# A change to a kernel

A Trainium2 kernel in raw Bass. Each change is traced through the code before it is run; then its result is given, and at the end why.

## The inputs

From the reference program:

~~~python
D_MODEL = 1024
BATCH = 1
SEQ = 256
DEPTH = 2
GRID_W = 64
CTX_LEN = 256
EPS = 1e-6
ROPE_BASE = 10000.0
QBLOCK = 128
N_MOD = 6
MLA_HEADS = 4
MLA_Q_RANK = 256
MLA_KV_RANK = 128
MLA_NOPE = 64
MLA_ROPE = 32
MLA_V = 64
MLA_SCALE = (MLA_NOPE + MLA_ROPE) ** -0.5
SWA_HEADS = 4
SWA_KV_HEADS = 2
SWA_HEAD_DIM = 64
SWA_WINDOW = 128
SWA_SCALE = SWA_HEAD_DIM ** -0.5
DIFF_HEADS = 4
DIFF_QK = 32
DIFF_V = 64
DIFF_SCALE = DIFF_QK ** -0.5
POOL_WINDOWS = (2, 4, 8, 16)
POOL_GROUP = 64
MIX_A = MLA_HEADS * MLA_V
MIX_B = SWA_HEADS * SWA_HEAD_DIM
MIX_C = DIFF_HEADS * DIFF_V
MIX_D = len(POOL_WINDOWS) * POOL_GROUP
D_MIX = MIX_A + MIX_B + MIX_C + MIX_D
IN_SIZES = (MLA_Q_RANK, MLA_KV_RANK, MLA_ROPE,
            SWA_HEADS * SWA_HEAD_DIM, SWA_KV_HEADS * SWA_HEAD_DIM, SWA_KV_HEADS * SWA_HEAD_DIM,
            2 * DIFF_HEADS * DIFF_QK, 2 * DIFF_HEADS * DIFF_QK, DIFF_HEADS * DIFF_V,
            MIX_D)
D_IN = sum(IN_SIZES)
N_EXPERT_GROUPS = 4
D_EXPERT = 512
def setup_inputs(seed: int = 0) -> dict:
    key = jax.random.key(seed)
    ks = jax.random.split(key, 24)
    f32 = jnp.float32
    def nrm(k, shape, scale):
        return jax.random.normal(k, shape, f32) * scale
    return {
        "x": nrm(ks[0], (BATCH, SEQ, D_MODEL), 1.0),
        "c": nrm(ks[1], (BATCH, D_MODEL), 1.0),
        "ctx": nrm(ks[2], (BATCH, CTX_LEN, D_MODEL), 1.0),
        "c_ctx": nrm(ks[3], (D_MODEL,), 1.0),
        "ada_w": nrm(ks[4], (DEPTH, D_MODEL, N_MOD * D_MODEL), 0.5 * D_MODEL ** -0.5),
        "ada_b": nrm(ks[5], (DEPTH, N_MOD * D_MODEL), 0.02),
        "norm_g": 1.0 + nrm(ks[6], (DEPTH, 4, D_MODEL), 0.05),
        "w_in": nrm(ks[7], (DEPTH, D_MODEL, D_IN), D_MODEL ** -0.5),
        "mla_q_gain": 1.0 + nrm(ks[8], (DEPTH, MLA_Q_RANK), 0.05),
        "mla_kv_gain": 1.0 + nrm(ks[9], (DEPTH, MLA_KV_RANK), 0.05),
        "mla_w_uq": nrm(ks[10], (DEPTH, MLA_Q_RANK, MLA_HEADS * (MLA_NOPE + MLA_ROPE)), MLA_Q_RANK ** -0.5),
        "mla_w_ukv": nrm(ks[11], (DEPTH, MLA_KV_RANK, MLA_HEADS * (MLA_NOPE + MLA_V)), MLA_KV_RANK ** -0.5),
        "swa_sink": nrm(ks[12], (DEPTH, SWA_HEADS), 0.5),
        "diff_lambda": nrm(ks[13], (DEPTH, 4, DIFF_QK), 0.1),
        "diff_subln": 1.0 + nrm(ks[14], (DEPTH, DIFF_V), 0.05),
        "pool_w": nrm(ks[15], (DEPTH, len(POOL_WINDOWS), POOL_GROUP, POOL_GROUP), POOL_GROUP ** -0.5),
        "pool_scale": 1.0 + nrm(ks[16], (DEPTH, MIX_D), 0.1),
        "w_out": nrm(ks[17], (DEPTH, D_MIX, D_MODEL), D_MIX ** -0.5),
        "router_gw": nrm(ks[18], (DEPTH, D_MODEL, N_EXPERT_GROUPS), D_MODEL ** -0.5),
        "router_gb": nrm(ks[19], (DEPTH, N_EXPERT_GROUPS), 0.01),
        "router_ew": nrm(ks[20], (DEPTH, D_MODEL, N_EXPERTS), D_MODEL ** -0.5),
        "router_eb": nrm(ks[21], (DEPTH, N_EXPERTS), 0.01),
        "exp_w_gu": nrm(ks[22], (DEPTH, N_EXPERTS, D_MODEL, 2 * D_EXPERT), D_MODEL ** -0.5),
        "exp_w_down": nrm(ks[23], (DEPTH, N_EXPERTS, D_EXPERT, D_MODEL), D_EXPERT ** -0.5),
    }
def setup_inputs(seed=0):
    import zlib
    import numpy as np
    out = dict(_drawn_inputs(seed))
    spreads = {}
    factors = {'mla_kv_gain': 8.0,
     'swa_sink': 64.0,
     'router_gb': 3.499,
     'diff_subln': 5.161,
     'router_eb': 5.585}
    for name, (base, spread) in spreads.items():
        noise = np.random.default_rng([zlib.crc32(name.encode()), seed]).standard_normal(out[name].shape)
        drawn = base * np.exp(spread * noise) if base else spread * noise
        out[name] = jnp.asarray(drawn.astype(out[name].dtype))
    for name, factor in factors.items():
        out[name] = (out[name] * factor).astype(out[name].dtype)
    return out
~~~

## The kernel

This version passes the check below. Parts that the changes do not touch are left out, as marked.

~~~python
import concourse.bass as bass
from concourse import mybir
from contextlib import ExitStack
import numpy as np
F32 = mybir.dt.float32
BF16 = mybir.dt.bfloat16
I32 = mybir.dt.int32
ALU = mybir.AluOpType
ACT = mybir.ActivationFunctionType
AX = mybir.AxisListType
ds = bass.ds
P = 128
D = 1024
KD = D // P
SEQ = 256
NTOK = 512
DEPTH = 2
GRID_W = 64
# ... lines 19 to 27 left out
N_EXP, N_GRP, PER_GRP, F_EXP = 16, 4, 4, 512
BLK = 32
MORE = NTOK // BLK - 1
QUADS = P // BLK
MAXBLK = (2 * NTOK + N_EXP * (BLK - 1)) // BLK
# ... lines 33 to 39 left out
CST = {}
def constants():
# ... lines 42 to 56 left out
    def rope(dim, start, stop):
        rows = SEQ // GRID_W
# ... lines 59 to 88 left out
    put("place", np.tile(np.arange(P) % BLK, (P, 1)))
    put("quad", np.arange(P)[:, None] // BLK)
    for layer, tiles in ((0, 4), (1, 2)):
        put(f"token{layer}", QUADS * np.tile(np.arange(P)[:, None] + P * np.arange(tiles)[None], (1, 2)))
    put("first", np.tile(4.0 - np.arange(4), (P, 1)))
# ... lines 94 to 99 left out
class Marks:
# ... lines 101 to 103 left out
    def sem(self, name):
        if name not in self.sems:
            self.sems[name] = self.ctx.enter_context(self.nc.semaphore(name))
        return self.sems[name]
    def mark(self, family, *keys, by=1):
        self.count[family] = self.count.get(family, 0) + by
        for key in keys:
            assert key not in self.where, key
            self.where[key] = (family, self.count[family])
        return self.sem(family), by
    def name(self, family, key):
        self.where[key] = (family, self.count[family])
    def at(self, *key):
        if self.known is None:
            return self.sem("unknown"), 1
        family, n = self.known.where[key]
        return self.sem(family), n
    def bank(self, *job):
        return (self.known or self).bank_of.get(job, 0)
def hybrid_block(nc, A, out, known=None):
    ctx = ExitStack()
    with ctx:
        M = Marks(nc, ctx, known)
        mark, at, sem = M.mark, M.at, M.sem
        def sb(name, shape, dt=F32):
            return ctx.enter_context(nc.sbuf_tensor(name, shape, dt))
        def scratch(name, shape, dt=F32):
            return nc.dram_tensor(name, shape, dt, kind="Internal").ap()
        h_rows = [scratch(f"h_rows{L}", (NTOK if L == 0 else SEQ, D)) for L in range(DEPTH)]
        y_rows = scratch("y_rows", (BLK * (MAXBLK + 1), D))
        vec_out = [scratch(f"vec_out{L}", (8 * KD, P)) for L in range(DEPTH)]
# ... lines 135 to 152 stand in the diff
                               ("bq", 2 * NTOK, "p (h t) -> p h t", dict(h=2)), ("bk", NTOK, None, {}),
                               ("dq", 4 * NTOK, "p (j v t) -> p j v t", dict(j=2, v=2)),
# ... lines 155 to 194 stand in the diff
        ident16 = sb("ident16", [P, P], BF16)
        w_uq = sb("w_uq", [P, 2, 384])
        w_ukv = sb("w_ukv", [P, 512])
# ... lines 198 to 206 stand in the diff
        ada_bT = sb("ada_bT", [P, 96])
# ... lines 208 to 214 stand in the diff
        neg_sink = sb("neg_sink", [P, DEPTH * 4])
        dl = sb("dl", [P, DEPTH, 4, DIFF_QK])
        dlp = sb("dlp", [P, DEPTH, 2, DIFF_QK])
        dls = sb("dls", [P, DEPTH * 2])
        neg_lam = sb("neg_lam", [P, DEPTH])
        subln = sb("subln", [P, DEPTH, 64])
# ... lines 221 to 236 left out
        tabs = [sb(f"tab{L}", [P, 64], I32) for L in range(DEPTH)]
        T_NB, T_START, T_CUM, T_TOTAL = 0, 16, 32, 48
        psum = ctx.enter_context(nc.psum_tensor("psum", [P, 8, 512], F32))
# ... lines 240 to 247 left out
        def q_tokens(L):
            return NTOK if L == 0 else SEQ
        def streams_of(n):
            return [(lo, lo + SEQ) for lo in range(0, n, SEQ)]
        def tiles(L):
            return q_tokens(L) // P
        K_SOME, K_DIFF = (0, 1, 2, 3, 6, 7), (4, 5)
# ... lines 255 to 260 stand in the diff
            return 2 * (len(units(L)) // 3) + 4 * q + 3 + AHEAD + 2
        def merged_at(L):
            return {diff_out(L, q) + 3: q for q in range(tiles(L)) if diff_out(L, q) + 3 < len(units(L)) + AHEAD}
        def rows_at(L):
            return 2 * (len(units(L)) // 3) - 2
# ... lines 266 to 269 left out
        ROPES = [{"kr": (kr[64:96, 0:SEQ], "mla", 64, 96), "bk": (bks[L][:, 0:SEQ], "swa", 0, P)} for L in range(DEPTH)]
        for L in range(DEPTH):
# ... lines 272 to 277 left out
        items = [("ada", 0, i) for i in range(4)] + [("in", 0, i) for i in range(3)]
        items += [("ada", 0, 4), ("in", 0, 3)] + [("ada", 0, i) for i in range(5, 12)] + [("ada", 1, i) for i in range(12)]
        items += [("out", 0, i) for i in range(2)]
        n_stage0 = len(items)
        items += [("in", 1, i) for i in range(4)] + [("out", 1, i) for i in range(2)]
        item_no = {it: n for n, it in enumerate(items)}
        first_buffers = {("ada", 0, 0): 0, ("ada", 0, 1): 1, ("ada", 0, 2): 2, ("ada", 0, 3): 5}
        buffers, n = [], 0
        for it in items[:n_stage0]:
            if it[:2] == ("ada", 0) and it[2] < 7:
                buffers.append(first_buffers.get(it, 0))
# ... lines 289 to 295 stand in the diff
                r, kk = i // 4, i % 4
                return A["ada_w"][L].rearrange("(p k) n -> p k n", k=KD)[:, 2 * kk:2 * kk + 2, r * 2048:(r + 1) * 2048]
            if kind == "in":
                a, b = IN_CHUNKS[i]
                return A["w_in"][L].rearrange("(k p) n -> p k n", p=P)[:, :, a:b]
            return A["w_out"][L].rearrange("(k p) n -> p k n", p=P)[:, :, i * 512:(i + 1) * 512]
# ... lines 302 to 312 left out
        def _(pe):
# ... lines 314 to 325 left out
            def square_part(S, tag, k, count, src):
                if k == 0:
                    reuse(B_SUM, ("sum_read", tag))
                pe.wait_ge(*at("sq", tag, k))
                nc.tensor.matmul(psum[:, B_SUM, 0:src.shape[1]], ones[:, :], src, start=(k == 0), stop=(k == count - 1))\
                    .then_inc(*mark(S, ("sq_used", tag, k)))
            def ada_item(S, it):
                _, L, i = it
                pe.wait_ge(*at("staged", item_no[it]))
                r, kk = i // 4, i % 4
# ... lines 336 to 411 left out
            def latent_projections(L):
                S, nq = f"pe_lat{L}", q_tokens(L)
                pe.wait_ge(*at("const"))
                for name in ("kr", "bk", "bq0", "bq1"):
                    x, kind, lo, hi = ROPES[L][name]
# ... lines 417 to 441 left out
            def mix(L):
# ... lines 443 to 485 left out
                def values(u):
                    kind, qt, h = U[u]
                    n, k0 = (4, 0) if qt < 2 else (2, 2)
                    pe.wait_ge(*at("probT", L, u))
                    if qt == 0 and h == 0:
                        pe.wait_ge(*at("v", L, kind))
                    t = take("o", L, u, banks=spare(ring))
                    for i in range(n):
                        v = {"mla": vas[L][:, k0 + i, h * 64:h * 64 + 64], "diff": dvs[L][:, k0 + i, h * 64:h * 64 + 64],
                             "swa": bvs[L][:, k0 + i, (h // 2) * 64:(h // 2) * 64 + 64]}[kind]
                        mm = nc.tensor.matmul(t[:, 0:64], probT[u % 2][:, i, :], v, start=(i == 0), stop=(i == n - 1))
                    mm.then_inc(*mark(S, ("filled", "o", L, u)))
# ... lines 498 to 506 left out
                for i in range(len(U) + AHEAD + 1):
# ... lines 508 to 513 left out
                    if i in ROPED_LATE:
                        x, kind, lo, hi = ROPES[L][ROPED_LATE[i]]
# ... lines 516 to 610 left out
            def route(L):
                S, nt = f"pe_route{L}", q_tokens(L) // P
                pe.wait_ge(*at("chosen", L))
                t = take("rk", L)
                nc.tensor.matmul(t[:, 0:(nt + 1) * 16], C("before"), chosen[:, 4 - nt:5, :], start=True, stop=False)
# ... lines 616 to 626 left out
            def experts(L):
                for bank in (1, 3):
                    pe.wait_ge(*at(*last_read[bank]))
                gu_ps, y_ps = psum[:, 1, :], psum[:, 3, :]
                x_ready, act_ready, actT_ready = sem(f"x_ready{L}"), sem(f"act_ready{L}"), sem(f"actT_ready{L}")
                gu_done, y_done, y_copied = sem(f"gu_done{L}"), sem(f"y_done{L}"), sem(f"y_copied{L}")
                def gate_up(g, place, landed=None):
                    pe.wait_ge(act_ready, g + 1)
# ... lines 635 to 689 stand in the diff
                for tt in (2 * s, 2 * s + 1):
                    pe.wait_ge(*at("xs", L, tt))
                for kk in range(KD // 2):
                    t = take("yT", L, s, kk)
                    for i in range(2):
                        k = 2 * kk + i
# ... lines 696 to 698 left out
                    mm.then_inc(*mark(S, ("filled", "yT", L, s, kk)))
# ... lines 700 to 729 left out
        def read(eng, *job):
            eng.wait_ge(*at("filled", *job))
            return psum[:, M.bank(*job), :]
        @block.scalar
        def _(act):
# ... lines 735 to 741 left out
            def finish_rstd(S, tag, last, span, width, free, bank=B_SUM):
                lo, hi = span
# ... lines 744 to 769 left out
            def modulate_combined(L, s):
                S = f"act_mod{L}{s}"
                act.wait_ge(*at("amp", L, 0))
                for kk in range(KD // 2):
                    src = read(act, "yT", L, s, kk)
# ... lines 775 to 779 left out
            def copy(S, dst, job, n=NTOK, lo=0, hi=P, scale=1.0, keys=()):
                src = read(act, *job)[lo:hi, 0:n]
                a(dst, src, ACT.Copy, scale=scale).then_inc(*mark(S, ("read", *job), *keys))
            def project(L):
# ... lines 784 to 803 left out
                for j in range(2):
                    copy(S, dvs[L][:, 2 * j:2 * j + 2, :].rearrange("p t c -> p (t c)"), (f"dv{j}", L),
                         keys=[("v", L, "diff")] if j else [])
                for j in range(2):
# ... lines 808 to 811 left out
                    src = read(act, f"u{j}", L)
# ... lines 813 to 815 left out
            def latent_projections(L):
# ... lines 817 to 821 left out
                for j in range(2):
                    copy(S, vas[L][:, 2 * j:2 * j + 2, :].rearrange("p t c -> p (t c)"), ("va", L, j),
                         keys=[("v", L, "mla")] if j else [])
            def mix(L):
# ... lines 826 to 828 left out
                def softmax(u):
# ... lines 830 to 837 left out
                    for v in range(2 if kind == "diff" else 1):
                        if v == 1 and U[u - 1][0] == "diff":
                            act.wait_ge(*at("prob", L, u - 1))
                        a((prob[u % (AHEAD + 1)] if v == 0 else prob2)[:, 0:nk], read(act, "s", L, u, v)[:, 0:nk], ACT.Exp,
                          bias=s_[:, v:v + 1], accum_out=s_[:, 2 + v:3 + v])\
                            .then_inc(*mark(S, ("read", "s", L, u, v), *([("prob", L, u)] if kind != "diff" else [])))
# ... lines 844 to 846 left out
                def probs_out(u):
                    kind, qt, h = U[u]
                    n = 4 if qt < 2 else 2
                    src = read(act, "pT", L, u)
                    if u >= 2:
                        act.wait_ge(*at("filled", "o", L, u - 2))
                    a(probT[u % 2][:, 0:n, :], src[:, 0:n * P].rearrange("p (k q) -> p k q", k=n), ACT.Copy)\
                        .then_inc(*mark(S, ("read", "pT", L, u), ("probT", L, u)))
                def merge(kind):
# ... lines 856 to 869 stand in the diff
                    if i in merged_at(L):
                        merge_diff(L, merged_at(L)[i])
                    if i == 2 * per + AHEAD + 4:
                        for j in range(2):
                            src = read(act, "pool", L, j)
                            a(mixT[:, 6 + j, 0:nq], src[:, 0:nq], ACT.Copy, scale=vecT[:, 70 + 2 * L + j:71 + 2 * L + j])\
# ... lines 876 to 882 left out
            def merge_diff(L, q):
                src = read(act, "mT", L, "diff", q)[:, 0:2 * P].rearrange("p (j c) -> p j c", j=2)
                a(mixT[:, 4:6, q * P:(q + 1) * P], src, ACT.Copy).then_inc(*mark(f"act_mix{L}", ("read", "mT", L, "diff", q), ("mixT", L, q)))
            def project_out(L):
# ... lines 887 to 889 left out
                def x_half(tt):
                    def src(half):
# ... lines 892 to 894 left out
                def evict(tt):
                    src = read(act, "xt", L, tt, 0).rearrange("p (k t) -> p k t", k=4)
                    a(hT[:, 0:4, tt * P:(tt + 1) * P], src, ACT.Copy).then_inc(*mark(S, ("read", "xt", L, tt, 0), ("xT", L, tt, 0)))
# ... lines 898 to 911 left out
            def route(L):
                S, nt = f"act_route{L}", tiles(L)
# ... lines 914 to 917 left out
            def experts(L):
                gu_done, silu_ready = sem(f"gu_done{L}"), sem(f"silu_ready{L}")
                y_done, y_copied = sem(f"y_done{L}"), sem(f"y_copied{L}")
# ... lines 921 to 936 left out
                total = act.value_load(tabs[L][0:1, T_TOTAL:T_TOTAL + 1], min_val=N_EXP, max_val=MAXBLK)
# ... lines 938 to 948 left out
            def combine(L):
                S, nt = f"act_comb{L}", tiles(L)
# ... lines 951 to 966 left out
            with nc.allow_non_contiguous_dma(reason="small vectors"):
                act.dma_start(c_sb[:, 0, :], A["c"].rearrange("o (p k) -> p (o k)", p=P)).then_inc(*mark("dma_c", by=16))
                act.dma_start(c_sb[:, 1, :], A["c_ctx"].rearrange("(p k) -> p k", p=P)).then_inc(*mark("dma_c", ("c",), by=16))
                lo, hi = CST["soon"]
# ... lines 971 to 1035 left out
        def _(v):
            tt_, ts, stt = nc.vector.tensor_tensor, nc.vector.tensor_scalar, nc.vector.scalar_tensor_tensor
# ... lines 1038 to 1042 left out
                nc.vector.tensor_copy(ada_sb[:, :], psum[:, B_ADA, :]).then_inc(*mark(S, ("ada_sb", L, r)))
            def ada_columns(S, L, r):
                t = read(v, "adaT", L, r).rearrange("p (q g c) -> p q g c", q=4, g=4)
                for q in range(4):
                    dst = mod[L][:, r * 16:(r + 1) * 16, :].rearrange("p (g q) s -> p q g s", q=4)[:, q, :, :]
# ... lines 1048 to 1061 left out
            def rope(S, L, name):
                x, kind, lo, hi = ROPES[L][name]
# ... lines 1064 to 1091 left out
            def mix(L):
# ... lines 1093 to 1111 left out
                def weigh(u):
# ... lines 1113 to 1116 left out
                    if kind == "swa":
                        v.wait_ge(*at("sink", L, u))
                        tt_(s_[:, 2:3], s_[:, 2:3], s_[:, 4:5], ALU.add).then_inc(*mark(S, ("denom", L, u)))
                        v.wait_ge(*at("denom", L, u))
                    if kind == "diff":
# ... lines 1122 to 1125 left out
                        stt(prob[u % (AHEAD + 1)][:, 0:nk], prob2[:, 0:nk], s_[:, 6:7], prob[u % (AHEAD + 1)][:, 0:nk], ALU.mult, ALU.add)\
                            .then_inc(*mark(S, ("prob", L, u)))
                    nc.vector.reciprocal(s_[:, 7:8], s_[:, 2:3]).then_inc(*mark(S, ("rinv", L, u)))
                def outputs(u):
                    kind, qt, h = U[u]
                    o_ = om[KINDS.index(kind) % 2]
                    keys = [("om", L, kind)] if u % per == per - 1 and kind != "diff" else []
                    if kind == "diff" and u % per == 0:
                        v.wait_ge(*at("filled", "mT", L, "mla", 1))
                    t = read(v, "o", L, u)
                    v.wait_ge(*at("rinv", L, u))
                    ts(o_[:, qt, h * 64:h * 64 + 64], t[:, 0:64], st[:, u % 8, 7:8], None, ALU.mult)\
# ... lines 1138 to 1143 stand in the diff
                        weigh(i - 1)
                    if i >= AHEAD + 2:
                        outputs(i - AHEAD - 2)
                    for q in range(tiles(L)):
                        if i == diff_out(L, q):
# ... lines 1149 to 1159 stand in the diff
                        _, la, ia = ada[done]
                        if ia % 4 == 3:
                            ada_rows(S, la, ia // 4)
                        if ia % 4 == 1 and (la, ia) != (0, 5):
                            ada_columns(S, *((la, ia // 4 - 1) if ia // 4 else (la - 1, 2)))
                        done += 1
                    if ada and i == len(U) + 1:
                        assert done == len(ada)
                        ada_columns(S, 1, 2)
                diff_norm(L, tiles(L) - 1)
            def diff_sums(L, q):
# ... lines 1171 to 1175 left out
                tt_(tmp, o_, o_, ALU.mult).then_inc(*mark(S, ("osq", L, q)))
                v.wait_ge(*at("osq", L, q))
                red(dstat[:, q, 0:4], tmp.rearrange("p (h c) -> p h c", h=HEADS), AX.X, ALU.add).then_inc(*mark(S, ("dsum", L, q)))
            def diff_norm(L, q):
# ... lines 1180 to 1182 left out
                tt_(o_, o_, dstat[:, q, 8:12].unsqueeze(2).to_broadcast([P, HEADS, 64]), ALU.mult).then_inc(*mark(S, ("on", L, q)))
                v.wait_ge(*at("on", L, q))
                tt_(o_, o_, subln[:, L, :].unsqueeze(1).to_broadcast([P, HEADS, 64]), ALU.mult).then_inc(*mark(S, ("om", L, "diff", q)))
            def add_out(L):
                S, n = f"v_out{L}", tiles(L)
                def update(tt):
                    v.wait_ge(*at("gate1_row", L, tt // 2))
                    v.wait_ge(*at(("o", L, tt), "rstd"))
                    if tt >= 2:
                        v.wait_ge(*at("h_tile", L, tt - 2))
                    for half in range(2):
# ... lines 1194 to 1198 left out
                        tt_(x_tok[:, tt, c], x_tok[:, tt, c], t, ALU.add).then_inc(*mark(S, ("x", L, 1, tt, half)))
                def evict(tt):
                    src = read(v, "xt", L, tt, 1).rearrange("p (k t) -> p k t", k=4)
                    nc.vector.tensor_copy(hT[:, 4:8, tt * P:(tt + 1) * P], src).then_inc(*mark(S, ("read", "xt", L, tt, 1), ("xT", L, tt, 1)))
# ... lines 1203 to 1222 left out
            def route(L):
                S, nt = f"v_route{L}", q_tokens(L) // P
# ... lines 1225 to 1233 left out
                first = C("first").unsqueeze(1).to_broadcast([P, nt, 4])
# ... lines 1235 to 1386 left out
            nc.vector.tensor_copy(ada_bT[:, :], t[:, P:P + 96]).then_inc(*mark(S0, ("read", "vec")))
# ... lines 1388 to 1407 left out
        def _(g_):
            gt = nc.gpsimd.tensor_tensor
            def cosines(L):
                S = f"g_rope{L}"
                order = ["kr", "bk", "bq0", "bq1", "qa0", "qa1", "qa2", "qa3", "dq0", "dk0", "dq1", "dk1"]
                for n, name in enumerate(order):
                    x, kind, lo, hi = ROPES[L][name]
# ... lines 1415 to 1444 left out
            def vectors(L):
                S = f"g_vec{L}"
                g_.wait_ge(*at("amp", L, 2))
                if L:
                    g_.wait_ge(*at("filled", "rowT", L - 1))
                nc.gpsimd.tensor_copy(row_src[:, 0:48].rearrange("p (i s k) -> p i s k", i=3, s=2),
                                      amp[L][:, 1:4, :, :].rearrange("p i k s -> p i s k"))
                nc.gpsimd.tensor_copy(row_src[:, 48:64].rearrange("p (s k) -> p s k", s=2),
                                      mod[L][:, 24:32, :].rearrange("p k s -> p s k")).then_inc(*mark(S, ("row_src", L)))
                g_.wait_ge(*at("small_w", L))
                if L:
                    g_.wait_ge(*at("filled", "lg", L - 1, tiles(L - 1) - 1))
# ... lines 1457 to 1460 left out
                g_.wait_ge(*at("row_sb", L))
                g_.dma_start(vec_out[L], row_sb[0:64, :]).then_inc(*mark(f"dma_vec_out{L}", ("vec_out", L), by=16))
                g_.wait_ge(*at("vec_out", L))
            def vector_row(L, which, s, dst, key):
                src = vec_out[L].rearrange("(j k) p -> j (k p)", k=KD)[2 * which + s]
                g_.dma_start(dst, src.partition_broadcast(P)).then_inc(*mark(f"dma_{key}{L}{s}", (key, L, s), by=16))
            def route(L):
                S, nt = f"g_route{L}", tiles(L)
# ... lines 1469 to 1474 left out
                for tt in range(nt):
                    g_.wait_ge(*at("h_scaled", L, tt))
                    if tt == 1 and nt > 2:
                        vector_row(L, ROW_GATE1, 1, gate1_row, "gate1_row")
                        vector_row(L, ROW_AMP2, 1, amp2_row, "amp2_row")
                    if tt:
                        g_.wait_ge(*at("h_stored", L, tt - 1))
                    g_.wait_ge(*at("shift2_row", L, tt // 2))
                    dst = h_out.rearrange("p (a k r) -> p k a r", a=QUADS, k=KD)
                    gt(dst, h_scaled[tt % 2].rearrange("p (k a r) -> p k a r", k=KD, a=QUADS),
                       shift2_row.rearrange("p (k a r) -> p k a r", k=KD, a=QUADS), ALU.add).then_inc(*mark(S, ("h_tile", L, tt)))
                    g_.wait_ge(*at("h_tile", L, tt))
# ... lines 1487 to 1494 stand in the diff
                g_.wait_ge(*at("slots", L))
                for tt in range(tiles(L)):
                    g_.wait_ge(*at("h_stored", L, tt))
                def gather(g, par):
                    nc.gpsimd.tensor_copy(slot_col[:, par:par + 1], slots[:, ds(g, 1)]).then_inc(col_ready, 1)
                    g_.wait_ge(col_ready, g + 1)
                    g_.sem_inc(sem("hold"), 1)
                    g_.indirect_dma_start(xg[par], None, h_parts, bass.IndirectOffsetOnAxis(ap=slot_col[:, par:par + 1], axis=0))\
                        .then_inc(sem(f"gathered{par}{L}"), 16)
# ... lines 1504 to 1506 left out
                total = g_.value_load(tabs[L][0:1, T_TOTAL:T_TOTAL + 1], min_val=N_EXP, max_val=MAXBLK)
                pairs = (total + 1) >> 1
                with g_.Fori(0, pairs) as pair:
                    for par in range(2):
                        g_.wait_ge(x_ready, pair * 2 + (par + 1))
                        g_.sem_inc(sem("hold"), 1)
# ... lines 1513 to 1518 stand in the diff
                g_.wait_ge(*at("banks_out", L))
                for tt in range(q_tokens(L) // P):
                    for which, dst in ((0, ya[tt]), (1, yb[tt])):
                        g_.indirect_dma_start(dst, None, y_rows,
                                              bass.IndirectOffsetOnAxis(ap=spos[:, which * (q_tokens(L) // P) + tt:which * (q_tokens(L) // P) + tt + 1], axis=0))\
                            .then_inc(*mark(f"dma_y{L}{tt}{which}", ("yb" if which else "ya", L, tt), by=16))
            g_.wait_ge(*at("staged", item_no[("in", 0, 3)]))
            lo, hi = CST["zeros"]
            for half in range(2):
                g_.dma_start(y_rows.rearrange("(p n) (h d) -> p n h d", p=P, h=2)[:, :, half, :],
                             A["constants"][:, lo:hi].unsqueeze(1).to_broadcast([P, y_rows.shape[0] // P, D // 2]))\
                    .then_inc(*mark("dma_y_zero", ("y_zero", half), by=16))
# ... lines 1531 to 1535 left out
                vectors(L)
                route(L)
                experts(L)
        @block.sync
        def _(sp):
# ... lines 1541 to 1577 stand in the diff
                sp.wait_ge(*at("filled", "pool", L, 1))
                for piece in PIECES:
                    load_piece(L, 0, 0, piece)
                for n in (hi - 2, hi - 1):
                    sp.wait_ge(*at("used", n))
# ... lines 1583 to 1604 stand in the diff
            sp.wait_ge(sem("dma_out"), 32)
        return M
_INS = ['x', 'c', 'ctx', 'c_ctx', 'ada_w', 'ada_b', 'norm_g', 'w_in', 'mla_q_gain', 'mla_kv_gain', 'mla_w_uq',
        'mla_w_ukv', 'swa_sink', 'diff_lambda', 'diff_subln', 'pool_w', 'pool_scale', 'w_out', 'router_gw',
        'router_gb', 'router_ew', 'router_eb', 'exp_w_gu', 'exp_w_down']
# ... lines 1610 to 1626 left out
~~~

## The check

Each version is built for the chip and then run in the instruction-level simulator with its race detector on. The run must end, and the outputs must be finite and agree with the reference within bounds. A version can fail by a data race, a semaphore race, a deadlock, NaN or inf, wrong values, a read of memory that it has not written, or a refusal by the build. The simulator fills memory that was never written with NaN and refuses most reads of bytes that still belong to an earlier tile.

## Change 1, to the kernel above

~~~diff
--- before.py
+++ after.py
@@ -135,18 +135,21 @@
         ROW_GATE1, ROW_AMP2, ROW_GATE3, ROW_SHIFT2 = range(4)
         EXP_W = 12 * D
         W = [sb(f"weights{i}", [P, EXP_W]) for i in range(2)]
-        w_gu = [W[i][:, 0:8 * D].rearrange("p (k c b j r) -> p k j c b r", k=KD, c=2, b=4, j=QUADS) for i in range(2)]
-        w_gu_in = [W[i][:, 0:8 * D].rearrange("p (k n) -> p k n", k=KD) for i in range(2)]
-        w_dn = [W[i][:, 8 * D:12 * D].rearrange("p (k n) -> p k n", k=4) for i in range(2)]
         stage = [W[i // 3][:, i % 3 * 4 * D:(i % 3 + 1) * 4 * D] for i in range(6)]
         x_tok = sb("x_tok", [P, 4, D])
         hT = sb("hT", [P, KD, NTOK])
         R1 = sb("R1", [P, 4 * D])
         rows = R1[:, :].rearrange("p (t d) -> p t d", t=4)
         mixT = hT
+        spare_w = sb("spare_w", [P, 4 * D])
         def part(region, lo, n, s=None, **kw):
             a = region[:, lo:lo + n]
             return a.rearrange(s, **kw) if s else a
+        PIECES = ("lo", "hi", "dn")
+        pieces = [{name: part(W[i], n * 4 * D, 4 * D) for n, name in enumerate(PIECES)} for i in range(2)]
+        pieces.append({"lo": hT[:, :, :].rearrange("p k t -> p (k t)"), "hi": R1[:, :], "dn": spare_w[:, :]})
+        w_gu = [[w[name].rearrange("p (k c b j r) -> p k j c b r", k=4, c=2, b=4, j=QUADS) for name in PIECES[0:2]] for w in pieces]
+        w_dn = [w["dn"].rearrange("p (k n) -> p k n", k=4) for w in pieces]
         places = {}
         o = 0
         for name, n, s, kw in (("qa", 4 * NTOK, "p (h t) -> p h t", dict(h=4)), ("ka", 4 * NTOK, "p (h t) -> p h t", dict(h=4)),
@@ -155,40 +158,40 @@
                                ("dk", 2 * NTOK, "p (h t) -> p h t", dict(h=2)), ("va", 4 * 256, "p (t c) -> p t c", dict(t=4)),
                                ("bv", 4 * P, "p (t c) -> p t c", dict(t=4)), ("dv", 4 * 256, "p (t c) -> p t c", dict(t=4)),
                                ("dg", 2 * NTOK, "p (j t) -> p j t", dict(j=2))):
-            places[name] = [part(W[L % 2], o, n, s, **kw) for L in range(DEPTH)]
+            places[name] = [part(W[0], o, n, s, **kw) for L in range(DEPTH)]
             o += n
         assert o <= EXP_W
         qas, kas, bqs, bks, dqs, dks, vas, bvs, dvs, dgs = places.values()
-        prob = [part(R1, i * NTOK, NTOK) for i in range(3)] + [sb("prob3", [P, NTOK])]
+        prob = [part(R1, i * NTOK, NTOK) for i in range(3)] + [part(spare_w, 0, NTOK)]
         prob2 = part(R1, 3 * NTOK, NTOK)
         probT = [part(R1, (4 + i) * NTOK, NTOK, "p (k q) -> p k q", k=4) for i in range(2)]
         rope_c = [part(R1, 6 * NTOK + i * SEQ, SEQ) for i in range(2)]
         rope_s = [part(R1, 7 * NTOK + i * SEQ, SEQ) for i in range(2)]
-        xg = [part(R1, i * 256, 256) for i in range(2)]
-        xgT = part(R1, 2 * 256, KD * BLK, "p (k s) -> p k s", k=KD)
         h_scaled = [part(R1, i * D, D) for i in range(2)]
         amp2_row, gate1_row = part(R1, 2 * D, D), part(R1, 3 * D, D)
-        gate3_row = [part(R1, (2 + s) * D, D) for s in range(2)]
-        ya = [part(W[1], 2 * i * D, D) for i in range(4)]
-        yb = [part(W[1], (2 * i + 1) * D, D) for i in range(4)]
+        gate3_row = [part(W[0], s * D, D) for s in range(2)]
+        ya = [part(R1 if i < 2 else spare_w, i % 2 * 2 * D, D) for i in range(4)]
+        yb = [part(R1 if i < 2 else spare_w, (i % 2 * 2 + 1) * D, D) for i in range(4)]
         lat = sb("lat", [P, 4 * NTOK])
         cq = part(lat, 0, 2 * NTOK, "p (j t) -> p j t", j=2)
         ckv = part(lat, 2 * NTOK, NTOK)
         kr = part(lat, 3 * NTOK, NTOK)
-        w_dn_ahead = [hT[:, 2 * k:2 * k + 2, :].rearrange("p k t -> p (k t)") for k in range(4)]
         y_sb = [part(lat, i * 256, 256) for i in range(2)]
         silu_g, act_rows = (part(lat, 512 + i * P, P) for i in range(2))
         actT = part(lat, 768, P, "p (b s) -> p b s", b=4)
+        xg = [part(lat, 896 + i * 256, 256) for i in range(2)]
+        xgT = part(lat, 896 + 2 * 256, KD * BLK, "p (k s) -> p k s", k=KD)
         om = [part(lat, i * 4 * 256, 4 * 256, "p (q c) -> p q c", q=4) for i in range(2)]
         PADW = 288
         up = [sb(f"up{j}", [P, 2, PADW]) for j in range(2)]
-        pab = sb("pab", [P, 4 * PADW])
-        pa, pb = (part(pab, i * 2 * PADW, 2 * PADW, "p (j t) -> p j t", j=2) for i in range(2))
-        h_out = part(pab, 0, D)
-        sqs = sb("sqs", [P, 2 * NTOK])
-        sq = [part(sqs, i * NTOK, NTOK) for i in range(2)]
-        shift2_row = sqs[:, :]
-        rstd = sb("rstd", [P, NTOK])
+        pab = part(spare_w, NTOK, 4 * PADW)
+        pa, pb = (part(spare_w, NTOK + i * 2 * PADW, 2 * PADW, "p (j t) -> p j t", j=2) for i in range(2))
+        h_out = pab[:, 0:D]
+        o = NTOK + 4 * PADW
+        sq = [part(spare_w, o + i * NTOK, NTOK) for i in range(2)]
+        shift2_row = part(spare_w, o, 2 * NTOK)
+        rstd = part(spare_w, o + 2 * NTOK, NTOK)
+        ada_sb = part(spare_w, o + 3 * NTOK, NTOK)
         cst = sb("cst", [P, CST["loaded"][1]])
         ones = sb("ones", [P, P])
         band = sb("band", [P, 2 * SEQ], BF16)
@@ -198,9 +201,10 @@
         w_rt = sb("w_rt", [P, KD, 20])
         w_pool = sb("w_pool", [P, 2, P])
         w_rta = sb("w_rta", [P, 2, KD, 20])
-        w_rtb = sb("w_rtb", [P, KD, 2, 20])
+        w_rtb = spare_w[:, o + 4 * NTOK:o + 4 * NTOK + KD * 40].rearrange("p (k s c) -> p k s c", k=KD, s=2)
         rt_c = sb("rt_c", [P, 2, 20])
-        row_src = sb("row_src", [P, 64])
+        row_src = part(spare_w, o + 4 * NTOK + KD * 40, 64)
+        assert o + 4 * NTOK + KD * 40 + 64 <= 4 * D
         row_sb = sb("row_sb", [P, P])
         vec_rows, bias_rows = (part(lat, D + i * P, P) for i in range(2))
         vecT = sb("vecT", [P, 74])
@@ -208,7 +212,6 @@
         c_sb = sb("c_sb", [P, 2, KD])
         c_t = sb("c_t", [P, 2, KD])
         silu_c = sb("silu_c", [P, KD, 32])
-        ada_sb = sb("ada_sb", [P, 512])
         mod = [sb(f"mod{L}", [P, 48, 2]) for L in range(DEPTH)]
         amp = [sb(f"amp{L}", [P, 4, KD, 2]) for L in range(DEPTH)]
         rt_b = sb("rt_b", [P, DEPTH, 20])
@@ -255,6 +258,8 @@
         AHEAD = 3
         ROPED_LATE = {3: "dq0", 4: "dk0", 5: "dq1", 6: "dk1"}
         KINDS = ("mla", "swa", "diff")
+        def uses(place):
+            return len(range(place, N_EXP, 3))
         def units(L):
             return [(kind, qt, h) for kind in KINDS for qt in range(q_tokens(L) // P) for h in range(HEADS)]
         def diff_out(L, q):
@@ -289,7 +294,7 @@
             else:
                 buffers.append(3 + n % 3)
                 n += 1
-        buffers += [n % 3 for n in range(len(items) - n_stage0)]
+        buffers += [3 + n % 3 for n in range(len(items) - n_stage0)]
         def stage_source(it):
             kind, L, i = it
             if kind == "ada":
@@ -635,55 +640,48 @@
                     pe.sem_inc(sem("pe_hold"), 1)
                     pe.wait_ge(x_ready, g + 1)
                     for k in range(KD):
+                        w = w_gu[place][k // 4]
                         if landed is not None and k % 4 == 0:
                             pe.wait_ge(sem(f"w_{('lo', 'hi')[k // 4]}{place}"), landed)
                             pe.sem_inc(sem("pe_hold"), 1)
                         for j in range(QUADS):
-                            mm = nc.tensor.matmul(gu_ps[BLK * j:BLK * j + BLK, 0:256], xgT[:, k, :], w_gu[place][:, k, j, :, :, :],
+                            mm = nc.tensor.matmul(gu_ps[BLK * j:BLK * j + BLK, 0:256], xgT[:, k, :], w[:, k % 4, j, :, :, :],
                                                   start=(k == 0), stop=(k == KD - 1), skip_group_check=True)
                         if k == KD // 2 - 1:
                             mm.then_inc(sem(f"lo_done{L}"), 1)
                     mm.then_inc(gu_done, 1)
-                def down(g, w):
+                def down(g, place):
                     pe.wait_ge(y_copied, g + 1)
                     pe.sem_inc(sem("pe_hold"), 1)
                     pe.wait_ge(actT_ready, g + 1)
                     for b in range(4):
                         for j in range(QUADS):
-                            mm = nc.tensor.matmul(y_ps[BLK * j:BLK * j + BLK, 0:256], actT[:, b, :], w[b][:, j * 256:(j + 1) * 256],
+                            mm = nc.tensor.matmul(y_ps[BLK * j:BLK * j + BLK, 0:256], actT[:, b, :], w_dn[place][:, b, j * 256:(j + 1) * 256],
                                                   start=(b == 0), stop=(b == 3), skip_group_check=True)
                     mm.then_inc(y_done, 1)
                 pe.wait_ge(*at("tab", L))
-                down_of = [[w_dn[p][:, kk, :] for kk in range(4)] for p in range(2)]
-                def expert(pair, par, w, w_last):
-                    place = (par + L) % 2
-                    n_blocks = pe.value_load(tabs[L][0:1, ds(pair * 2 + (T_NB + par), 1)], min_val=1, max_val=MORE + 1)
-                    start = pe.value_load(tabs[L][0:1, ds(pair * 2 + (T_START + par), 1)], min_val=0, max_val=MAXBLK)
-                    landed = (pair + (L * (N_EXP // 2) + 1)) * 16
+                def expert(triple, place, first=False):
+                    before = L * uses(place)
+                    n_blocks = pe.value_load(tabs[L][0:1, ds(triple * 3 + (T_NB + place), 1)], min_val=1, max_val=MORE + 1)
+                    start = pe.value_load(tabs[L][0:1, ds(triple * 3 + (T_START + place), 1)], min_val=0, max_val=MAXBLK)
+                    landed = (triple + (before + 1)) * 16
                     gate_up(start, place, landed)
-                    if w_last is not None:
-                        down(start - 1, w_last)
-                    if w is w_dn_ahead:
-                        pe.wait_ge(*at("ahead", L))
-                    else:
-                        before = L * (N_EXP // 2 - (1 if par else 0))
-                        own = pair if par == 0 and not (isinstance(pair, int) and pair == 0) else pair + 1
-                        pe.wait_ge(sem(f"w_dn{place}"), (own + before) * 16)
+                    if not first:
+                        down(start - 1, (place + 2) % 3)
+                    pe.wait_ge(sem(f"w_dn{place}"), landed)
                     pe.sem_inc(sem("pe_hold"), 1)
                     with pe.If(n_blocks > 1):
                         with pe.Fori(start + 1, start + n_blocks) as g:
                             gate_up(g, place)
-                            down(g - 1, w)
-                even, odd = down_of[L % 2], down_of[1 - L % 2]
-                expert(0, 0, even, None)
-                expert(0, 1, odd, even)
-                expert(1, 0, w_dn_ahead, odd)
-                expert(1, 1, odd, w_dn_ahead)
-                with pe.Fori(2, N_EXP // 2) as pair:
-                    expert(pair, 0, even, odd)
-                    expert(pair, 1, odd, even)
+                            down(g - 1, place)
+                for place in range(3):
+                    expert(0, place, first=(place == 0))
+                with pe.Fori(1, N_EXP // 3) as triple:
+                    for place in range(3):
+                        expert(triple, place)
+                expert(N_EXP // 3, 0)
                 total = pe.value_load(tabs[L][0:1, T_TOTAL:T_TOTAL + 1], min_val=N_EXP, max_val=MAXBLK)
-                down(total - 1, odd)
+                down(total - 1, 0)
                 pe.wait_ge(y_done, total)
                 pe.sem_inc(gu_done, 1)
             def turn_combined(S, L, s):
@@ -856,14 +854,14 @@
                     for j in range(2):
                         copy(S, mixT[:, 2 * KINDS.index(kind) + j, 0:nq], ("mT", L, kind, j), nq)
                 for i in range(len(U) + AHEAD):
+                    if i == rows_at(L) + 1:
+                        copy(S, row_sb[0:64, :], ("rowT", L), P, hi=64, keys=[("row_sb", L)])
                     if i < len(U):
                         softmax(i)
                     if i >= AHEAD:
                         probs_out(i - AHEAD)
                     if i in (per + AHEAD + 4, 2 * per + AHEAD + 4):
                         merge(KINDS[(i - AHEAD - 4) // per - 1])
-                    if i == rows_at(L) + 1:
-                        copy(S, row_sb[0:64, :], ("rowT", L), P, hi=64, keys=[("row_sb", L)])
                     for q in range(tiles(L)):
                         if i == diff_out(L, q) + 1:
                             diff_rstd(L, q)
@@ -1138,6 +1136,11 @@
                         .then_inc(*mark(S, ("read", "o", L, u), *keys))
                 done = 0
                 for i in range(len(U) + AHEAD + 2):
+                    if i == rows_at(L) + 1:
+                        t = read(v, "rt_c", L)[:, 0:40].rearrange("p (s c) -> p s c", s=2)
+                        v.wait_ge(*at("rows", L))
+                        tt_(rt_c[:, :, :], t, rt_b[:, L, :].unsqueeze(1).to_broadcast([P, 2, 20]), ALU.add)\
+                            .then_inc(*mark(S, ("read", "rt_c", L)))
                     if i < len(U):
                         maxima(i)
                     if 1 <= i < len(U) + 1:
@@ -1149,11 +1152,6 @@
                             diff_sums(L, q)
                         if i == diff_out(L, q) + 2:
                             diff_norm(L, q)
-                    if i == rows_at(L) + 2:
-                        t = read(v, "rt_c", L)[:, 0:40].rearrange("p (s c) -> p s c", s=2)
-                        v.wait_ge(*at("rows", L))
-                        tt_(rt_c[:, :, :], t, rt_b[:, L, :].unsqueeze(1).to_broadcast([P, 2, 20]), ALU.add)\
-                            .then_inc(*mark(S, ("read", "rt_c", L)))
                     if i in ROPED_LATE:
                         rope_late(S, L, ROPED_LATE[i])
                     while done < len(ada) and done * len(U) <= (i - 1) * len(ada):
@@ -1487,8 +1485,6 @@
                     g_.dma_start(h_rows[L][tt * P:(tt + 1) * P, :], h_out).then_inc(*mark(f"dma_h{L}{tt}", ("h_stored", L, tt), by=16))
                     if tt == 1 and nt > 2:
                         vector_row(L, ROW_SHIFT2, 1, shift2_row, "shift2_row")
-                for s in range(nt // 2):
-                    vector_row(L, ROW_GATE3, s, gate3_row[s], "gate3_row")
             def experts(L):
                 x_ready, col_ready = sem(f"x_ready{L}"), sem(f"col_ready{L}")
                 h_parts = h_rows[L].rearrange("t (a c) -> (t a) c", a=QUADS)
@@ -1513,6 +1509,10 @@
                         gather(pair * 2 + (par + 2), par)
                 for par in range(2):
                     g_.wait_ge(sem(f"gathered{par}{L}"), pairs * 16 + 16)
+                g_.wait_ge(sem(f"lo_done{L}"), total)
+                g_.sem_inc(sem("hold"), 1)
+                for s in range(tiles(L) // 2):
+                    vector_row(L, ROW_GATE3, s, gate3_row[s], "gate3_row")
                 for par in range(2):
                     g_.wait_ge(sem(f"y_stored{par}{L}"), ((total + (1 - par)) >> 1) * (16 * QUADS) + 16 * QUADS)
                 g_.sem_inc(sem("hold"), 1)
@@ -1541,37 +1541,32 @@
             def load(n):
                 it = items[n]
                 buf = buffers[n]
-                if buf in buffers[:n] and n != n_stage0 + buf:
+                if buf in buffers[:n] and n != n_stage0 + buf - 3:
                     last = max(i for i in range(n) if buffers[i] == buf)
                     sp.wait_ge(*at("used", last))
                 dst = staged(it) if it[0] != "ada" else stage[buf].rearrange("p (k c) -> p k c", k=2)
                 sp.dma_start(dst, stage_source(it)).then_inc(*mark(f"dma_stage{buf}", ("staged", n), by=16))
-            PIECES = {"lo": "lo_done", "hi": "gu_done", "dn": "y_done"}
-            def load_piece(L, e, par, piece):
+            DONE = {"lo": "lo_done", "hi": "gu_done", "dn": "y_done"}
+            def load_piece(L, e, place, piece):
                 gu = A["exp_w_gu"][L].rearrange("e (k p) n -> e p k n", p=P)
                 dn = A["exp_w_down"][L].rearrange("e (k p) n -> e p k n", p=P)
                 def pick(x):
                     return x[e] if isinstance(e, int) else x[ds(e, 1), :, :, :].squeeze(0)
-                place = (par + L) % 2
-                if piece == "lo":
-                    sp.dma_start(w_gu_in[place][:, 0:4, :], pick(gu)[:, 0:4, :]).then_inc(sem(f"w_lo{place}"), 16)
-                elif piece == "hi":
-                    sp.dma_start(w_gu_in[place][:, 4:8, :], pick(gu)[:, 4:8, :]).then_inc(sem(f"w_hi{place}"), 16)
-                else:
-                    sp.dma_start(w_dn[place], pick(dn)).then_inc(sem(f"w_dn{place}"), 16)
+                dst = pieces[place][piece].rearrange("p (k n) -> p k n", k=4)
+                src = {"lo": pick(gu)[:, 0:4, :], "hi": pick(gu)[:, 4:8, :], "dn": pick(dn)}[piece]
+                sp.dma_start(dst, src).then_inc(sem(f"w_{piece}{place}"), 16)
             sp.dma_start(x_tok[:, 0:2, :], A["x"][0].rearrange("(t p) d -> p t d", p=P)).then_inc(*mark("dma_x0", ("x_rows", 0), by=16))
             sp.dma_start(x_tok[:, 2:4, :], A["ctx"][0].rearrange("(t p) d -> p t d", p=P)).then_inc(*mark("dma_x1", ("x_rows", 1), by=16))
             load(0)
             for L in range(DEPTH):
                 lo, hi = (1, n_stage0) if L == 0 else (n_stage0, len(items))
                 if L:
-                    cum = sp.value_load(tabs[L - 1][0:1, T_CUM + N_EXP - 2:T_CUM + N_EXP - 1], min_val=1, max_val=MAXBLK)
-                    for n, done in enumerate(("lo_done", "gu_done")):
+                    cum = sp.value_load(tabs[L - 1][0:1, T_CUM + N_EXP - 3:T_CUM + N_EXP - 2], min_val=1, max_val=MAXBLK)
+                    for n, done in enumerate(DONE.values()):
                         sp.wait_ge(sem(f"{done}{L - 1}"), cum)
                         sp.sem_inc(sem("sp_hold"), 1)
                         load(lo + n)
-                    lo += 2
-                    sp.wait_ge(*at("yb", L - 1, q_tokens(L - 1) // P - 1))
+                    lo += 3
                 for n in range(lo, hi):
                     load(n)
                 sp.wait_ge(*at("filled", "o", L, len(units(L)) - 1))
@@ -1583,22 +1578,21 @@
                 for piece in PIECES:
                     load_piece(L, 1, 1, piece)
                 sp.wait_ge(*at("filled", "lg", L, tiles(L) - 1))
-                dn = A["exp_w_down"][L, 2].rearrange("(k p) n -> p k n", p=P)
-                for k in range(4):
-                    sp.dma_start(w_dn_ahead[k], dn[:, k, :]).then_inc(*mark(f"dma_ahead{L}", *([("ahead", L)] if k == 3 else []), by=16))
+                load_piece(L, 2, 2, "lo")
+                for tt in range(tiles(L)):
+                    sp.wait_ge(*at("h_stored", L, tt))
+                load_piece(L, 2, 2, "hi")
+                load_piece(L, 2, 2, "dn")
                 sp.wait_ge(*at("tab", L))
-                def next_expert(pair, par):
-                    cum = sp.value_load(tabs[L][0:1, ds(pair * 2 + (T_CUM - 2 + par), 1)], min_val=1, max_val=MAXBLK)
-                    for piece, done in PIECES.items():
-                        if piece == "dn" and isinstance(pair, int) and par == 0:
-                            break
+                def next_expert(triple, place):
+                    cum = sp.value_load(tabs[L][0:1, ds(triple * 3 + (T_CUM - 3 + place), 1)], min_val=1, max_val=MAXBLK)
+                    for piece, done in DONE.items():
                         sp.wait_ge(sem(f"{done}{L}"), cum)
-                        load_piece(L, pair * 2 + par, par, piece)
-                next_expert(1, 0)
-                next_expert(1, 1)
-                with sp.Fori(2, N_EXP // 2) as pair:
-                    next_expert(pair, 0)
-                    next_expert(pair, 1)
+                        load_piece(L, triple * 3 + place, place, piece)
+                with sp.Fori(1, N_EXP // 3) as triple:
+                    for place in range(3):
+                        next_expert(triple, place)
+                next_expert(N_EXP // 3, 0)
             for tt in range(2):
                 sp.wait_ge(*at("x", DEPTH - 1, 2, tt))
                 sp.dma_start(out[0, tt * P:(tt + 1) * P, :], ya[tt]).then_inc(*mark("dma_out", by=16))
~~~

### Trace

1. Hunks in order.
- Buffers: `spare_w` [P, 4096] is added. `pieces` has three places: W[0], W[1], and hT (`lo`), R1 (`hi`), spare_w (`dn`). Layer 1's projections move to W[0], `gate3_row` to W[0][0:2048], `ya`/`yb` to R1 and spare_w, and `xg`/`xgT` to lat. prob[3], pab, sq, shift2_row, rstd, ada_sb, w_rtb and row_src become slices of spare_w.
- `uses(place)` is added. Layer 1's staging goes to buffers 3 to 5.
- PE: experts run in triples.
- Scalar: the rowT copy moves to the top of step `rows_at + 1`. Vector: the rt_c read moves from the end of step `rows_at + 2` to the top of `rows_at + 1`.
- GpSimd: the gate3 rows load after `lo_done >= total`.
- Sync: `load`, `load_piece`, `next_expert` and the layer-1 prefetch change.

2. Space in bytes per partition. Added: 16384. Removed: prob3 2048, pab 4608, sqs 4096, rstd 2048, w_rtb 1280, row_src 256, ada_sb 2048, which is 16384. Net growth is zero, so the allocation that fitted still fits.

3. Slices of spare_w: prob[3] 0..512, pab 512..1664, sq 1664..2688, rstd ..3200, ada_sb ..3712, w_rtb ..4032, row_src ..4096. They are disjoint, apart from shift2_row over sq and h_out over pab (512..1536), both of which were shared before. The assert holds at exactly 4096. In lat: y_sb 0..512, silu_g and act_rows to 768, actT to 896, xg to 1408, xgT to 1664, below 2048.

4. Shapes. A piece has 4096 elements; k=4, c=2, b=4, j=4 leaves r=32. `w[:, k % 4, j, :, :, :]` gives 2*4*32 = 256 columns, as the output needs. `w_dn` has n=1024 and `j * 256` covers it. The DMA side is [P, 4, 1024] for gu's halves and for dn (512 rows = 4*128). Reaching SBUF through dim 0 as partitions is kept everywhere.

5. PE loop by hand. Place 0 gets e = 0,3,6,9,12,15 (6 uses); place 1 gets 1,4,7,10,13 (5); place 2 gets 2,5,8,11,14 (5). Layer 0, triple 0: landed is 16. Triple 4, place 2: e=14, landed 80. The tail `expert(5, 0)`: e=15, landed 96. Layer 1, place 0, triple 0: before=6, landed 112, the seventh load. The previous block's down uses `(place + 2) % 3`: for e=3 this is place 2, which holds e=2. The last `down(total - 1, 0)` matches e=15. Each expert waits for `w_dn{place}` before any of its own downs. These counts agree.

6. Sync loop. `next_expert(1, 0)` reads T_CUM[0], loads e=3 and needs lo_done, gu_done and y_done to reach e=0's blocks. Can this stall? The last down of e=0 is issued after `gate_up` of e=1, whose weights were issued before the loop. e=2 is also loaded before it, so the next downs advance too. The final trip reads T_CUM[12] for e=15. Two loads of one piece never overlap, because the second waits on a matmul that waited for the first; that satisfies the Trainium skill's warning in "DMA: Bandwidth & Descriptors" about two DMAs in flight on one semaphore.

7. First filling of place 2. `lo` into hT waits for the last `("filled", "lg", ...)`, the logit matmul on hT; the old dn-ahead load overwrote all of hT behind that same wait. `hi` and `dn` also wait for every `h_stored`. That store follows `h_tile`, which consumes h_scaled and shift2_row and needs amp2_row and gate1_row already used. PE's reads of prob, sq, ada_sb, w_rtb and row_src precede the last lg matmul; "TensorE: Matmul & The Clock Gate" states that matmuls complete in program order. Some last readers of rstd and pab stand in left-out lines, but they feed mixT or earlier steps of the same chain.

8. xg in lat against om. The first gather follows all h_stored waits; those depend on the output projection, which needs mixT, which needs the transposes of om. The order holds for every tile.

9. gate3_row over W[0]'s `lo`. The last reader is e=15's first four k steps. `lo_done` rises once per gate_up, at `k == KD // 2 - 1`, and the last block brings it to total. The GpSimd wait `g_.wait_ge(sem(f"lo_done{L}"), total)` therefore covers the read and, through landed, the load. PE needs nothing from that GpSimd point: the gathers are already issued. No cycle arises.

10. ya/yb over R1 and spare_w. They are gathered after the y_stored waits and `banks_out`. All y blocks stored means every down finished, including e=14's dn in spare_w, and every hi read of R1 precedes its own down. Closed by the y_stored count for the total.

11. Layer 1 staging. T_CUM + 13 covers e=13, the last user of W[1] (e=14 is in place 2, e=15 in place 0). Items n_stage0+0,1,2 get buffers 3,4,5 and wait for lo_done, gu_done and y_done respectively, matching the three pieces. `n != n_stage0 + buf - 3` skips only those. Item +3 has buffer 3 and waits for item +0's use; `out` items take 4 and 5. The removed yb wait protected W[1] from ya/yb, which no longer live there. Before layer 1's experts, W[0] waits for the last o and pool matmuls, W[1] for the last two staged items.

12. Do layer 1's early writes hit yb[3] (spare_w 3072..4096) or ya[3] too soon? `row_src` sits inside yb[3], and `vectors(1)` waits for amp and the old rowT only, both early. The printed call order shows `vectors(L)` after left-out lines; whether `cosines(1)` comes first is not printed. If so, it waits on layer 1 projections, hence hT, `xs` of every tile, and the yb reads. sq (1664..2688) over yb[2] and ya[3] is likewise written after latents from the combined hT, provided the projection follows both streams. The lines of combine and its scratch are left out. This remains the riskiest place, without a printed contradiction.

13. W[0] projections over gate3_row and e=15's weights: qa is 0..2048, and all ten places total 12288 = 12*D. Writes need hT of layer 1, made from combined tiles that have used gate3_row, behind y_done of every block.

14. Moved reads. rows_at is 30 for 48 units and 14 for 24. Vector now needs rt_c at the top of step 31, before maxima(31). Could PE need maxima or softmax of 31 first? The pipeline is three units deep: values at step i need probT of unit i-4, made by Scalar in step i-1, so a PE filling in step 30 or 31 does not need Scalar's or Vector's step 31. PE's exact step for rowT and rt_c is left out; both moves only release the banks sooner. For layer 0, amp 2's ada columns come well before step 30. A fill as late as step 32 would deadlock, yet the old Scalar read in step `rows_at + 1` makes a fill in step `rows_at` likely.

15. Weighing: counts, shapes, space and the visible waits agree. The riskiest new access is the sharing of spare_w by yb[3] and layer 1's row_src; it closes only through the chain of `xs` waits in `turn_combined` and the projections, partly unprinted. The forecast is a pass.

Verdict before the run: it passes the check (chance of passing: 77 in 100).

### Result

The version passed the check. It also gave the right result on a Trainium2 chip.

## Why change 1 passed

A near version failed with a data race:

~~~text
RaceCondition: Single-core race (core 0)
WRITE(weights1) without proper synchronization with prior op WRITE(weights1) that updates dma_stage3 to 144, but this WRITE only waited on dma_stage3 >= 128. Both are SDMA packets (numbered per (queue, engine) ring, over the whole run, in the order their producers registered them): prior is packets on HWDGE queue of SP (qSPDynamicHW) engines 0,1,2,3,4,5,6,7,8,9,10,11,12,13,14,15 (#80 on engine 0); current is packets on HWDGE queue of SP (qSPDynamicHW) engines 0,1,2,3,4,5,6,7,8,9,10,11,12,13,14,15 (#83 on engine 0): same ring (engine 0), but no packet from #80 up to (not including) #83 carries  [cut]
[cut]
~~~

From that version to this one:

~~~diff
--- before.py
+++ after.py
@@ -1542,5 +1542,5 @@
                 it = items[n]
                 buf = buffers[n]
-                if buf in buffers[:n] and n != n_stage0 + buf:
+                if buf in buffers[:n] and n != n_stage0 + buf - 3:
                     last = max(i for i in range(n) if buffers[i] == buf)
                     sp.wait_ge(*at("used", last))
~~~

Each layer-1 item now stages into a third of `weights1`: `3 + n % 3` gives buffers 3, 4, 5, 3, 4, 5. The first three are guarded by `sp.wait_ge(sem(f"{done}{L - 1}"), cum)`. The last three reuse the same slots and need `sp.wait_ge(*at("used", last))`. The condition `n != n_stage0 + buf - 3` exempts exactly the first three.

With `n != n_stage0 + buf`, the exempt items are `n_stage0 + 3`, `+ 4` and `+ 5`, the ones that need the wait. The code gives `dma_stage3` eight layer-0 loads, 128, so item `n_stage0` raises it to 144. The message names a write to `weights1` with a prior that brings `dma_stage3` to 144 and a wait only on 128. Packets #80 and #83 are three apart, so the pair is likely items `n_stage0` and `n_stage0 + 3`.

The shared HWDGE queue does not help: the Trainium skill's "DMA: Bandwidth & Descriptors" says two DMAs through one engine are not ordered in their writes, and the message agrees. PE's use of the first item can also be overtaken. In the kernel before the change, layer 1 used buffers 0 to 2, and there `n_stage0 + buf` was the right exemption.

The trace in hindsight. The forecast was right. Step 11 decided it: it checked that the exemption "skips only those" first three and that "Item +3 has buffer 3 and waits for item +0's use".

Step 1 is false in "from the end of step `rows_at + 2`": the rt_c read stood before `rope_late` and the `ada` loop of that step.

Step 11 is false in "The removed yb wait protected W[1] from ya/yb": the loads behind that wait went to buffers 0 to 2, which lie in W[0]. It kept item `n_stage0 + 2` off the `dn` third of W[0] until the last downs there were done; the new wait on `y_done` does that for the `dn` third of W[1].

Step 12 (order of `cosines(1)` and `combine`) and step 14 (PE's step for rowT and rt_c) rested on left-out lines, as did part of step 7 on the last readers of rstd and pab. The pass shows no race or deadlock there in the simulator. The chip run gave the right result, which does not prove that order.

To carry over. When staging buffers are renumbered, list for each item its slot and whether the first-use exemption applies, and check that every reuse of a slot still waits for the previous item's use; one DMA queue does not order two writes.
